# A change to a kernel

A Trainium2 kernel in Tile. Each change is traced through the code before it is run; then its result is given, and at the end why.

## The reference

~~~python
import jax, jax.numpy as jnp
from jax import lax
import numpy as np
D_MODEL = 2048
BATCH = 1
SEQ = 512
DEPTH = 1
HEAD_DIM = 128
N_HEADS_A = D_MODEL // 256
N_KV_A = max(1, N_HEADS_A // 4)
N_HEADS_B = D_MODEL // 256
GRID_W = 64
NA_ROWS = 8
NA_COLS = 16
Q_BLOCK = 128
ROPE_THETA = 10000.0
ROPE_AXIS_DIM = HEAD_DIM // 2
D_FF = -(-(8 * D_MODEL) // (3 * 256)) * 256
NORM_EPS = 1e-6
IN_SPLITS = (
    N_HEADS_A * HEAD_DIM,
    N_KV_A * HEAD_DIM,
    N_KV_A * HEAD_DIM,
    N_HEADS_B * HEAD_DIM,
    N_HEADS_B * HEAD_DIM,
    N_HEADS_B * HEAD_DIM,
    D_MODEL,
    D_MODEL,
)
D_IN = sum(IN_SPLITS)
kernel_name = "hybrid_gqa_natten_gated_encoder_block"
def rms_norm(x, w):
    xf = x.astype(jnp.float32)
    y = xf * lax.rsqrt(jnp.mean(xf * xf, axis=-1, keepdims=True) + NORM_EPS)
    return (y * w.astype(jnp.float32)).astype(x.dtype)
def axial_rope_tables(S):
    t = jnp.arange(S, dtype=jnp.int32)
    row = (t // GRID_W).astype(jnp.float32)
    col = (t % GRID_W).astype(jnp.float32)
    inv = ROPE_THETA ** (-jnp.arange(0, ROPE_AXIS_DIM, 2, dtype=jnp.float32) / ROPE_AXIS_DIM)
    ang = jnp.concatenate([row[:, None] * inv[None], col[:, None] * inv[None]], axis=-1)
    return jnp.cos(ang), jnp.sin(ang)
def apply_rope(x, cos, sin):
    xf = x.astype(jnp.float32).reshape(*x.shape[:-1], HEAD_DIM // 2, 2)
    x0, x1 = xf[..., 0], xf[..., 1]
    c = cos[None, :, None, :]
    s = sin[None, :, None, :]
    out = jnp.stack([x0 * c - x1 * s, x0 * s + x1 * c], axis=-1)
    return out.reshape(x.shape).astype(x.dtype)
def global_gqa(q, k, v):
    B, S, HQ, hd = q.shape
    KVH = k.shape[2]
    G = HQ // KVH
    nb = S // Q_BLOCK
    scale = hd ** -0.5
    qb = q.reshape(B, nb, Q_BLOCK, KVH, G, hd).transpose(1, 0, 2, 3, 4, 5)
    def one_block(qblk):
        s = jnp.einsum('bqkgd,bskd->bkgqs', qblk, k).astype(jnp.float32) * scale
        p = jax.nn.softmax(s, axis=-1).astype(v.dtype)
        return jnp.einsum('bkgqs,bskd->bqkgd', p, v)
    o = lax.map(one_block, qb)
    return o.transpose(1, 0, 2, 3, 4, 5).reshape(B, S, HQ * hd)
def neighbourhood_attention(q, k, v, rpb):
    B, S, H, hd = q.shape
    rows = S // GRID_W
    kr = min(NA_ROWS, rows)
    nk = kr * NA_COLS
    nb = S // Q_BLOCK
    scale = hd ** -0.5
    t = jnp.arange(S, dtype=jnp.int32)
    r = t // GRID_W
    col = t % GRID_W
    rs = jnp.clip(r - kr // 2, 0, rows - kr)
    cs = jnp.clip(col - NA_COLS // 2, 0, GRID_W - NA_COLS)
    key_r = rs[:, None, None] + jnp.arange(kr, dtype=jnp.int32)[None, :, None]
    key_c = cs[:, None, None] + jnp.arange(NA_COLS, dtype=jnp.int32)[None, None, :]
    shape3 = (S, kr, NA_COLS)
    idx = (key_r * GRID_W + key_c).reshape(nb, Q_BLOCK, nk)
    rel_r = jnp.broadcast_to(key_r - r[:, None, None] + (NA_ROWS - 1), shape3).reshape(nb, Q_BLOCK, nk)
    rel_c = jnp.broadcast_to(key_c - col[:, None, None] + (NA_COLS - 1), shape3).reshape(nb, Q_BLOCK, nk)
    qb = q.reshape(B, nb, Q_BLOCK, H, hd).transpose(1, 0, 2, 3, 4)
    def one_block(args):
        qblk, ib, rr, rc = args
        kb = k[:, ib]
        vb = v[:, ib]
        bias = rpb[:, rr, rc].astype(jnp.float32)
        s = jnp.einsum('bqhd,bqnhd->bhqn', qblk, kb).astype(jnp.float32) * scale + bias[None]
        p = jax.nn.softmax(s, axis=-1).astype(v.dtype)
        return jnp.einsum('bhqn,bqnhd->bqhd', p, vb)
    o = lax.map(one_block, (qb, idx, rel_r, rel_c))
    return o.transpose(1, 0, 2, 3, 4).reshape(B, S, H * hd)
def setup_inputs(seed: int = 0) -> dict:
    key = jax.random.key(seed)
    ks = jax.random.split(key, 20)
    f32 = jnp.float32
    D = D_MODEL
    def w(k, shape, fan_in):
        return jax.random.normal(k, shape, f32) * (fan_in ** -0.5)
    def gain(k, shape):
        return 1.0 + 0.05 * jax.random.normal(k, shape, f32)
    return {
        "x": jax.random.normal(ks[0], (BATCH, SEQ, D), f32),
        "c": jax.random.normal(ks[1], (BATCH, D), f32),
        "w_ada": w(ks[2], (DEPTH, D, 6 * D), D) * 0.5,
        "b_ada": 0.02 * jax.random.normal(ks[3], (DEPTH, 6 * D), f32),
        "norm1_w": gain(ks[4], (DEPTH, D)),
        "w_in": w(ks[5], (DEPTH, D, D_IN), D),
        "q_norm_w": gain(ks[6], (DEPTH, HEAD_DIM)),
        "k_norm_w": gain(ks[7], (DEPTH, HEAD_DIM)),
        "nat_rpb": 0.1 * jax.random.normal(ks[8], (DEPTH, N_HEADS_B, 2 * NA_ROWS - 1, 2 * NA_COLS - 1), f32),
        "w_oa": w(ks[9], (DEPTH, N_HEADS_A * HEAD_DIM, D), N_HEADS_A * HEAD_DIM),
        "w_ob": w(ks[10], (DEPTH, N_HEADS_B * HEAD_DIM, D), N_HEADS_B * HEAD_DIM),
        "w_out": w(ks[11], (DEPTH, D, D), D),
        "norm2_w": gain(ks[12], (DEPTH, D)),
        "w_ffn_gate": w(ks[13], (DEPTH, D, D_FF), D),
        "w_ffn_up": w(ks[14], (DEPTH, D, D_FF), D),
        "w_ffn_down": w(ks[15], (DEPTH, D_FF, D), D_FF),
        "final_w": gain(ks[16], (D,)),
    }
def reference(x, c, w_ada, b_ada, norm1_w, w_in, q_norm_w, k_norm_w, nat_rpb,
              w_oa, w_ob, w_out, norm2_w, w_ffn_gate, w_ffn_up, w_ffn_down, final_w):
    B, S, D = x.shape
    cos, sin = axial_rope_tables(S)
    offs = np.cumsum(IN_SPLITS)[:-1].tolist()
    c_act = jax.nn.silu(c)
    for l in range(DEPTH):
        mod = c_act @ w_ada[l] + b_ada[l]
        sh1, sc1, g1, sh2, sc2, g2 = [m[:, None, :] for m in jnp.split(mod, 6, axis=-1)]
        h = rms_norm(x, norm1_w[l]) * (1.0 + sc1) + sh1
        proj = h @ w_in[l]
        qa, ka, va, qb, kb, vb, ga, gb = jnp.split(proj, offs, axis=-1)
        qa = qa.reshape(B, S, N_HEADS_A, HEAD_DIM)
        ka = ka.reshape(B, S, N_KV_A, HEAD_DIM)
        va = va.reshape(B, S, N_KV_A, HEAD_DIM)
        qa = apply_rope(rms_norm(qa, q_norm_w[l]), cos, sin)
        ka = apply_rope(rms_norm(ka, k_norm_w[l]), cos, sin)
        ya = global_gqa(qa, ka, va)
        yb = neighbourhood_attention(
            qb.reshape(B, S, N_HEADS_B, HEAD_DIM),
            kb.reshape(B, S, N_HEADS_B, HEAD_DIM),
            vb.reshape(B, S, N_HEADS_B, HEAD_DIM),
            nat_rpb[l])
        merged = jax.nn.sigmoid(ga) * (ya @ w_oa[l]) + jax.nn.sigmoid(gb) * (yb @ w_ob[l])
        x = x + g1 * (merged @ w_out[l])
        h2 = rms_norm(x, norm2_w[l]) * (1.0 + sc2) + sh2
        ff = (jax.nn.silu(h2 @ w_ffn_gate[l]) * (h2 @ w_ffn_up[l])) @ w_ffn_down[l]
        x = x + g2 * ff
    return rms_norm(x, final_w)
_drawn_inputs = setup_inputs
def setup_inputs(seed=0):
    import zlib
    import numpy as np
    out = dict(_drawn_inputs(seed))
    spreads = {}
    factors = {'b_ada': 3.074,
     'norm1_w': 8.0,
     'q_norm_w': 8.0,
     'k_norm_w': 8.0,
     'nat_rpb': 8.0,
     'norm2_w': 3.782}
    for name, (base, spread) in spreads.items():
        noise = np.random.default_rng([zlib.crc32(name.encode()), seed]).standard_normal(out[name].shape)
        drawn = base * np.exp(spread * noise) if base else spread * noise
        out[name] = __import__('jax').numpy.asarray(drawn.astype(out[name].dtype))
    for name, factor in factors.items():
        out[name] = (out[name] * factor).astype(out[name].dtype)
    return out
~~~

## The kernel

This version passes the check below. Parts that the changes do not touch are left out, as marked.

~~~python
import collections
import contextlib
import functools
import itertools
from contextlib import ExitStack
import numpy as np
import concourse.bass as bass
import concourse.tile as tile
from concourse import mybir
from concourse._compat import with_exitstack
from concourse.masks import make_identity
F32 = mybir.dt.float32
# ... lines 13 to 18 left out
D = 2048
T = 512
NT = T // P
# ... lines 22 to 56 left out
def moving_columns(w, *parts):
    w = w.copy()
    for rows, cols in parts:
        w[rows, cols] = streams_apart(w[rows, cols])
# ... lines 61 to 84 left out
def encoder_block(ctx: ExitStack, tc, xp, xT, c, ada1_w, ada2_w, b_ada, norm1_w, w_in, q_norm_w, k_norm_w, bias,
# ... lines 86 to 99 left out
    def more_buffers(raw, whl):
        wbufs["more"] = {"raw": raw, "whl": whl}
        taken.update({t: -1 - taken[t] for t in ("raw", "whl")})
# ... lines 103 to 113 left out
    dram = ctx.enter_context(tc.tile_pool(name="dram", bufs=1, space=bass.MemoryType.DRAM))
# ... lines 115 to 132 left out
        return ap.rearrange("p (h e i) -> p h i e", e=2, i=n // 2)
    def in_turn(o, n=256):
        return o.rearrange("p (h i e) -> p h i e", e=2, i=n // 2)
    def apart(o, n=256):
        return o.rearrange("p (h i e) -> p h e i", e=2, i=n // 2)
    def mm3(o, lh, ll, rh, rl, start, stop, n=0, **kw):
        if n:
            o, rh, rl = in_turn(o, n), streams(rh, n), streams(rl, n)
        nc.tensor.matmul(o, lh, rh, start=start, stop=False, **kw)
        nc.tensor.matmul(o, lh, rl, start=False, stop=False, **kw)
        nc.tensor.matmul(o, ll, rh, start=False, stop=stop, **kw)
    def unit(w, k0, nk, c0, ncol):
        raw = raw_tile()
        r3 = raw[:, :nk * ncol].rearrange("p (k n) -> p k n", k=nk)
        nc.sync.dma_start(r3, w[k0 * P:(k0 + nk) * P, c0:c0 + ncol].rearrange("(k p) n -> p k n", p=P))
        return raw[:, :nk * ncol], r3
    def wsplit(w, k0, nk, c0, ncol, eng=V):
        raw, _ = unit(w, k0, nk, c0, ncol)
        hi, lo = wtiles()
        split(hi[:, :nk * ncol], lo[:, :nk * ncol], raw, eng)
        v = lambda t: t[:, :nk * ncol].rearrange("p (k n) -> p k n", k=nk)
        return v(hi), v(lo)
    bg = []
    later = []
    soon = []
# ... lines 158 to 164 stand in the diff
    def pump():
        due = [f for n, f in soon if n <= 0]
        soon[:] = [(n - 1, f) for n, f in soon if n > 0]
        for f in due:
            f()
        if later:
            later.pop(0)()
        advance(bg)
        slot()
    def finish():
# ... lines 175 to 181 stand in the diff
            pump()
    def advance(work):
        if work:
            try:
                next(work[0])
            except StopIteration:
                work.pop(0)
                advance(work)
    def form1(ws, c0, g, xs, banks, evac):
        nk = 8 // g
        n = len(xs)
        for k0 in range(0, n, nk):
            m = min(nk, n - k0)
            for w, bs in zip(ws, banks):
                hi, lo = wsplit(w, k0, m, c0, g * P)
                for kk in range(m):
                    xh, xl = xs[k0 + kk]
                    for j in range(g):
                        sl = slice(j * P, (j + 1) * P)
                        mm3(bs[j], hi[:, kk, sl], lo[:, kk, sl], xh, xl, k0 + kk == 0, k0 + kk == n - 1, 256)
                    if kk == m // 2 - 1:
                        slot()
                pump()
        for wi, bs in enumerate(banks):
# ... lines 206 to 248 left out
    p_x = tc.alloc_tile_pool(name="p_x", bufs=1, side="right")
# ... lines 250 to 256 left out
    silu = p_x.tile([P, 1], F32, name="silu")
    S.activation(silu, ones[:, 0:1], AF.Silu)
    zero = lambda: p_x.tile([P, 1], F32, tag="zero", name="zero", bufs=1)
# ... lines 260 to 276 left out
    mod = {"pool": None, "queue": nc.gpsimd, "next": 0, "end": 112}
    fetched = collections.deque()
    behind = tc.keep_in_program_order
    def fetch():
        while mod["pool"] and len(fetched) < 3 and mod["next"] < mod["end"]:
            n = mod["next"]
            w = mod["pool"].tile([P, 1024], F32, tag="mw", name="mw", bufs=3)
            mod["queue"].dma_start(w, ada2_w[n * P:(n + 1) * P, :])
            fetched.append(w)
            mod["next"] += 1
# ... lines 287 to 291 left out
    def ada_acc(bias, done):
        acc = mod["pool"].tile([P, 1024], F32, tag="acc", name="acc", bufs=mod["accs"])
# ... lines 294 to 296 left out
        for k in range(KT):
            fetch()
            part = fetched.popleft()
# ... lines 300 to 309 left out
    def row_sum(acc, q, tag, dst, then=None):
        hl = [mod["pool"].tile([P, 512], F32R, tag="acc" + t, name="acc" + t, bufs=1) for t in "hl"]
        split(*hl, acc[:, q * 512:(q + 1) * 512], pin=behind)
        soon.append((2, lambda: row_products(hl, tag, dst, then)))
    def row_products(hl, tag, dst, then):
# ... lines 315 to 323 left out
        soon.append((2, keep))
    def ada_mod(k0, to):
        halves = [dram.tile([1, 512], F32, name=f"md{k0}{q}") for q in range(2)]
        def columns():
# ... lines 328 to 330 left out
            soon.append((2, lambda: ada_done(y, k0, 4, *to)))
        def done(acc):
            soon.append((1, functools.partial(row_sum, acc, 0, "Y", halves[0])))
            soon.append((4, functools.partial(row_sum, acc, 1, "Y", halves[1], lambda: soon.append((1, columns)))))
        return ada_acc(None, done)
    def ada_gate(col, dst):
        return ada_acc(col, lambda acc: soon.extend((1 + q, functools.partial(row_sum, acc, q, "YT"[q], dst[q]))
                                                    for q in range(2)))
    def rows(dst, src):
        for q in range(4):
            nc.gpsimd.dma_start(dst[:, q * 512:(q + 1) * 512], src[q].partition_broadcast(P).rearrange("p o d -> p (o d)"))
    p_h = tc.alloc_tile_pool(name="p_h", bufs=1, side="left")
    p_q = tc.alloc_tile_pool(name="p_q", bufs=1, side="left")
    st = lambda dt: p_q.tile([P, 512], dt, tag="st", name="st", bufs=2 * NT)
    q_acc = [st(F32) for _ in range(NT)]
    rp = p_q.tile([P, NT, 2, HD], F32, name="rp")
    g_acc = [p_x.tile([P, T], F32, name=f"g_acc{j}") for j in range(12)]
    xnT = [p_h.tile([P, T], F32, tag=f"h{k}l", name=f"xnT{k}") for k in range(KT)]
    sums = [p_x.tile([P, T], F32, name=f"sq_sum{e}") for e in range(2)]
    addends = list(sums)
    for k in range(KT):
# ... lines 352 to 355 left out
        sq = p_x.tile([P, T], F32, tag="sq", name="sq", bufs=5)
# ... lines 357 to 362 left out
        else:
            addends.append(sq)
# ... lines 365 to 368 left out
    call = p_x.tile([P, D], F32, name="call")
    upper = []
    for q in range(4):
# ... lines 372 to 376 left out
        else:
            upper.append((call[:, q * 512:(q + 1) * 512], cb))
# ... lines 379 to 388 left out
    def token_rstd():
        with tc.high_priority():
# ... lines 391 to 397 left out
            r = rsqrt_mean(ssq[:, :NT], D, NT, *(p_x.tile([P, 24], F32, tag=t, name=t, bufs=1) for t in ("first", "second")))
            rb = bank(next(turn))
            for i in range(NT):
                rows_spread[:] = [wide(rb, r[:, i:i + 1], i)]
            rw = p_x.tile([P, T], F32, name="rw")
            spread.append(S.activation(rw, rb, AF.Copy))
# ... lines 404 to 410 left out
    def ada1_part(k, j, y):
        raw = p_x.tile([P, D], F32, tag="raw", name="raw", bufs=3)
# ... lines 413 to 429 left out
    def features(k0, k1):
        with tc.high_priority():
            for k in range(k0, k1):
# ... lines 433 to 435 left out
                hT.append(pair(p_h, f"h{k}", T, 1))
# ... lines 437 to 443 left out
    def ada1_halves(j):
        half = D // 2
        raw = p_x.tile([P, D], F32, tag="raw", name="raw", bufs=3)
# ... lines 447 to 457 left out
        with tc.high_priority():
            with tc.issue_after((scaled(0) if j else rest).ins), tc.issue_after(rest.ins):
                V.scalar_tensor_tensor(raw[:, half:half + P], o, 1.0, ident, op0=ALU.mult, op1=ALU.mult, accum_out=y[:, 1:2])
            if j == 0:
                V.tensor_add(y[:, 0:1], y[:, 0:1], y[:, 1:2])
                first_scale.append(V.tensor_scalar(s1[:, 0:1], y[:, 0:1], n1[:, 0:1], sn[:, 0:1], op0=ALU.mult, op1=ALU.add))
            else:
                first_scale.append(V.scalar_tensor_tensor(t1[:, 0:1], y[:, 0:1], b_sh1[:, 0:1], y[:, 1:2], op0=ALU.add,
# ... lines 466 to 471 left out
    for k1 in range(1, KT + 1):
# ... lines 473 to 486 left out
        if k1 == KT:
            kv = []
            for i in range(NT):
                kv.append(st(F32))
                S.activation(kv[i], kv_b[i], AF.Copy)
        for c0, accs, ends in GROUPS:
            if k1 not in ends:
                continue
            a0 = ends[ends.index(k1) - 1]
            ws = {}
            for k in range(a0, k1, 2):
                m = min(2, k1 - k)
                hi, lo = wsplit(w_in, k, m, c0, 512)
                ws.update({k + e: (hi[:, e], lo[:, e]) for e in range(m)})
            for i, acc in enumerate(accs):
                sl = slice(i * P, (i + 1) * P)
                b = bank(next(turn))
                for k in range(a0, k1):
                    (wh, wl), (hh, hl) = ws[k], hT[k]
                    if accs is q_acc:
                        mm3(b, hh[:, sl], hl[:, sl], wh, wl, k == a0, k == k1 - 1, 256)
                    else:
                        mm3(b, wh[:, sl], wl[:, sl], hh, hl, k == a0, k == k1 - 1, 256)
                if a0 == 0:
                    S.activation(acc, b, AF.Copy)
                else:
                    V.tensor_add(acc, acc, b)
        if k1 < KT:
# ... lines 515 to 521 stand in the diff
            o = aside.tile([P, T], F32, tag="go", name="go")
            S.activation(o, b, AF.Sigmoid)
            nc.scalar.dma_start(dst[j], o)
        return evac
    def gates(dst, base, j0, j1):
        for j in range(j0, j1, 2):
            form1([w_in], base + j * P, 2, hT, [[bank("mm"), bank("mm")]], keep_gate(dst[j:]))
    def half(t, n=2):
        return t.rearrange("p (a q n) -> p a q n", q=2, n=256) if n == 2 else t.rearrange("p (q n) -> p q n", q=2)
    ORDER = (1, 2, 3, 5, 6, 7, 4)
    LATE = (1, 5, 6, 7, 4, 2, 3)
    HALVES = (1,), (2, 3), (5, 6), (7, 4)
    BANK = {1: "mm", 2: "mm", 3: "mm", 5: "mm", 6: "S", 7: "S", 4: "Y"}
    FIRST = {1: "S", 2: "S", 3: "Y", 5: "T", 6: "mm", 7: "mm", 4: "mm"}
    def stirred(b):
        for o in range(0, 4 * P, P):
            last = behind(nc.tensor.transpose(b[:, o:o + P], ident, ident))
        stir_last.append(last.ins)
    stir_last = []
    def after_stir():
        return tc.issue_after(stir_last.pop()) if stir_last else contextlib.nullcontext()
    def form_pool(name, side):
        return tc.alloc_tile_pool(name=name, bufs=1, side=side, reuse_waits="tile")
    def split7(parts, tiles, kinds):
        d = {}
# ... lines 547 to 552 left out
    def wforms(w, k0, c0, turned=False, late=False):
        rt = []
        for a in range(2):
            raw, r3 = unit(w, k0 + 2 * a, 2, c0, 512)
            rt.append((raw, r3[:, :, :256], r3[:, :, 256:]))
# ... lines 558 to 584 left out
    def xforms(pool, s, sa, sb):
# ... lines 586 to 591 left out
        if s == 1:
            put_off.append(late_split)
# ... lines 594 to 598 left out
        d.update({r: tuple(blk(h, n) for h in x56) for n, r in enumerate((5, 6))})
# ... lines 600 to 645 left out
    p_a = tc.alloc_tile_pool(name="p_a", bufs=1, side="right")
# ... lines 647 to 655 left out
    def norm_rope(src, nh, i, r, w, dst):
# ... lines 657 to 659 left out
        a, b, rot = (p_a.tile([P, 512], F32, tag="rt", name="rt", bufs=3) for _ in range(3))
# ... lines 661 to 672 left out
    kT = pair(p_a, "k", 2 * T, 1)
    def rstds(srcs, nh):
        ssq = small.tile([P, 16], F32, tag="ssq16", name="ssq16")[:, :NT * nh]
        for i, src in enumerate(srcs):
            head_ssq(src, nh, ssq[:, nh * i:nh * i + nh])
        r = rsqrt_mean(ssq, HD, NT * nh)
        return [r[:, nh * i:nh * i + nh] for i in range(NT)]
    def normed(srcs, nh, w, dst):
        rs = rstds(srcs, nh)
        for i, r in enumerate(rs):
            norm_rope(srcs[i], nh, i, r, w, dst)
            yield
    def values():
        for i in range(NT):
            v = st(F32R)
            vA.append((v[:, :256], v[:, 256:]))
            split(*vA[i], kv[i][:, 256:])
            if i % 2:
                yield
    vA = []
    q = pair(p_a, "q", 4 * T, 1)
    bg.extend([normed(kv, 2, nw["k"], kT), normed(q_acc, 4, nw["q"], q), values()])
    q1 = [st(F32) for _ in range(NT)]
    p_w = tc.alloc_tile_pool(name="p_w0", bufs=1, side="right")
    mod.update(pool=p_w, end=16, accs=1)
# ... lines 698 to 704 stand in the diff
        o = aside.tile([P, T], F32, tag="y", name="yo")
        S.activation(o.rearrange("p (h e i) -> p h e i", e=2, i=P), apart(yb), AF.Copy)
        nc.scalar.dma_start(y_d[h], o)
    def softmax(pool, src, scale, w, bufs=2):
        mx = small.tile([P, 1], F32, tag="mx", name="mx")
        V.reduce_max(mx, src, axis=AX.X)
        V.tensor_scalar(mx, mx, -scale, None, op0=ALU.mult)
        e = pool.tile([P, 512], F32, tag="e", name="e", bufs=bufs)[:, :w]
        sm = small.tile([P, 1], F32, tag="sm", name="sm")
        S.activation(e.rearrange("p (e i) -> p e i", e=2), src.rearrange("p (i e) -> p e i", e=2), AF.Exp, bias=mx, scale=scale,
                     accum_out=sm)
        rs = small.tile([P, 1], F32, tag="rs", name="rs")
        V.reciprocal(rs, sm)
        V.tensor_scalar(e, e, rs, None, op0=ALU.mult)
        return e
    def att_a(h, q, j, kv):
        kh, kl = (t[:, kv * T:(kv + 1) * T] for t in kT)
        vs = slice(kv * HD, (kv + 1) * HD)
        pts = []
        for i in range(NT):
            if i % 2 == 0:
                pts.append(pair(p_a, "pt", 2 * T, 3))
            sl = slice(j * T + i * P, j * T + (i + 1) * P)
            sc = bank("S")
            mm3(sc, q[0][:, sl], q[1][:, sl], kh, kl, True, True, T)
            e = softmax(p_a, sc, SCALE, T)
            tp = bank("T")
            for k in range(NT):
                nc.tensor.transpose(tp[:, k * P:(k + 1) * P], e[:, k * P:(k + 1) * P], ident)
            hi, lo = (t.rearrange("p (k q) -> p k q", k=NT)[:, :, i % 2 * P:(i % 2 + 1) * P] for t in pts[-1])
            split(hi, lo, tp.rearrange("p (k q) -> p k q", k=NT))
        yb = bank("Y")
        for n, pt in enumerate(pts):
            ys = yb[:, n * 256:(n + 1) * 256]
            for k in range(NT):
                ks = slice(k * 256, (k + 1) * 256)
                mm3(ys, vA[k][0][:, vs], vA[k][1][:, vs], pt[0][:, ks], pt[1][:, ks], k == 0, k == NT - 1, 256)
        keep_y(h, yb)
    for h in range(4):
        att_a(h, q, h, 0)
# ... lines 745 to 759 stand in the diff
    class Cut:
        def __init__(self, tiles, t):
            self.tiles, self.t0 = tiles, t * 256
        def __getitem__(self, ix):
            c = ix[2] if len(ix) > 2 else slice(0, 256)
            return self.tiles[ix[1]][:, self.t0 + c.start:self.t0 + c.stop]
    hs, whole = [], []
    def whole_features(s):
        if s == 0:
            p_o.append(tc.alloc_tile_pool(name="p_o", bufs=1, side="right", reuse_waits="tile"))
        f = (p_o[0].tile([P, 2048], F32, tag="c", name="hc", bufs=1) if s != 1 else
             p_o[0].tile([P, 2048 + 64], F32, tag="whl", name="hw", bufs=1)[:, :2048])
        for k in range(4):
            V.tensor_add(f[:, k * 512:(k + 1) * 512], *hT[4 * s + k])
        whole.append(f)
    def feature_forms(s):
        v = whole[s].rearrange("p (a q t n) -> p a q t n", a=2, q=2, t=2)
        a11, a21, a12, a22 = v[:, 0, :, 0], v[:, 0, :, 1], v[:, 1, :, 0], v[:, 1, :, 1]
        sa = p_o[0].tile([P, 1024], F32, tag="ta", name="sa", bufs=2)
        sb = p_o[0].tile([P, 1024], F32, tag="tb", name="sb", bufs=1)
        (sa0, sa1), (sb0, sb1) = ([t[:, i * 512:(i + 1) * 512].rearrange("p (q n) -> p q n", q=2) for i in range(2)] for t in (sa, sb))
        V.tensor_add(sa0, a21, a22)
        V.tensor_sub(sa1, sa0, a11)
        V.tensor_sub(sb0, a11, a21)
# ... lines 784 to 791 left out
        hs.append(d)
    wf, ff = (lambda n, f=f: functools.partial(f, n) for f in (whole_features, feature_forms))
    FORMS = [None, None, wf(0), wf(1), ff(0), wf(2), ff(1), ff(2), wf(3), ff(3)]
    later.extend(f or (lambda: None) for f in FORMS)
# ... lines 796 to 801 left out
    def gates7(n):
        c = []
        def dst():
            c.append(result())
# ... lines 806 to 820 left out
    wq.release()
    wq = None
    more_buffers(0, 0)
    p_w = tc.alloc_tile_pool(name="p_w", bufs=1, side="right")
    mod.update(pool=p_w, end=80, accs=2)
    mods.extend(ada_mod(k, (s2, b_sc2, n2, t2, b_sh2)) for k in range(4, KT, 4))
    g1_d, g2_d = ([dram.tile([1, 512], F32, name=f"g{n}d{q}") for q in range(4)] for n in (1, 2))
    mods.extend(ada_gate(c * D + q * 512, dst[q:]) for c, dst in ((2, g1_d), (5, g2_d)) for q in (0, 2))
    fetch()
    p_b = tc.alloc_tile_pool(name="p_b", bufs=1, side="right")
    def att_b(h, q, k, v, vs):
        bm = p_b.tile([P, 512], F32, tag="bm", name="bm", bufs=2)
# ... lines 833 to 838 left out
        pt = pair(p_b, "pt", 1024, 2)
        for gs, b2, o in (((1, 2), inner, 512), ((0, 3), edge, 0)):
# ... lines 841 to 844 left out
            s = p_b.tile([P, 512], F32, tag="sb", name="sb", bufs=2)
# ... lines 846 to 850 left out
            e = p_b.tile([P, 512], F32, tag="e", name="e", bufs=3)
# ... lines 852 to 854 left out
                             accum_out=sm[:, n:n + 1])
            V.reciprocal(rs, sm)
            for n in range(2):
                V.tensor_scalar(e[:, n * 256:(n + 1) * 256], e[:, n * 256:(n + 1) * 256], rs[:, n:n + 1], None, op0=ALU.mult)
            tp = bank("T")
            for j, at in enumerate((0, 1, 2, 3) if o else (2, 3, 1, 0)):
                nc.tensor.transpose(tp[:, j * P:(j + 1) * P], e[:, at * P:(at + 1) * P], ident)
            split(*(t[:, o:o + 512] for t in pt), tp)
            slot()
        yb = bank("Y")
        for n, (kk, at, to) in enumerate(((1, slice(5, 7), slice(2, 4)), (0, slice(3, 5), slice(1, 3)),
                                          (2, slice(0, 8, 7), slice(0, 4, 3)), (3, slice(1, 3), slice(0, 2)))):
            mm3(by(yb)[:, to], v[kk][0][:, vs], v[kk][1][:, vs], *(by(t)[:, at] for t in pt), n == 0, n == NT - 1,
                skip_group_check=True)
        o = aside.tile([P, T], F32, tag="y", name="yo")
        for to, src in ((o[:, :320], yb[:, 192:]), (o[:, 320:], yb[:, :192])):
            S.activation(to, src, AF.Copy)
        nc.scalar.dma_start(y_d[8 + h], o)
    def tokens_split(hi, lo, b):
        e_i = lambda t: t.rearrange("p (h e i) -> p h e i", e=2, i=P)
        split(e_i(hi), e_i(lo), apart(b))
    def queries(hi, lo, b):
        tokens_split(hi[:, 64:], lo[:, 64:], b)
        for t in (hi, lo):
            S.activation(t[:, :64], t[:, T:], AF.Copy)
# ... lines 880 to 886 stand in the diff
        form1([w_in], QB + h0 * HD, 2, hT, [[bank("mm"), bank("mm")]], lambda w, j, b: queries(*qs[j], b))
        form1([w_in], KB + h0 * HD, 2, hT, [[bank("mm"), bank("mm")]], lambda w, j, b: tokens_split(*ks[j], b))
        if hp % 2 == 0:
            v = [pair(p_b, "v", 512, NT) for _ in range(NT)]
            for i in range(0, NT, 2):
                vr = raw_tile("vr")
                nc.sync.dma_start(vr.rearrange("p (i n) -> p i n", i=2), v_d[hh][:, i:i + 2])
                for e in range(2):
# ... lines 895 to 907 stand in the diff
    class Tokens:
        def __init__(self, t):
            self.t = t
        def __getitem__(self, ix):
            t, c = divmod(ix[1].start // P, 2)
            return self.t[:, t, c * P:(c + 1) * P]
    def gated(src, dst):
        def evac(w, j, b):
            g = io.tile([P, T], F32, tag="io", name="g")
            nc.sync.dma_start(g, src[j])
            if any(src[j] is t for t in sg_a[:12]):
                S.activation(g, g, AF.Sigmoid)
            V.tensor_mul(dst(j), g, b)
        return evac
    turn = itertools.cycle(("mm", "mm", "S"))
    later.extend([lambda: None] * 3 + [lambda h=h: attended(yT[h], 8 + h, raw_tile("yr")[:, :T]) for h in range(8)])
# ... lines 924 to 936 stand in the diff
        tag = next(turn)
        form1([w_ob], j * P, 2, yT, [[bank(tag), bank(tag)]], gated(sg_b[j:], lambda e: o[e]))
        for e in range(2):
            V.tensor_add(o[e], o[e], oa[j // 2][:, e * 512:(e + 1) * 512])
        mx.append(pair(p_m, f"m{j // 2}", 1024, 1))
        for e in range(2):
            mT.append(tuple(Tokens(half(t)[:, :, e]) for t in mx[-1]))
            (mh, ml), o3 = (t.t for t in mT[-1]), o[e].rearrange("p (t n) -> p t n", t=2)
            if j + 2 < KT:
                split(mh, ml, o3)
# ... lines 947 to 955 stand in the diff
    wq = tc.alloc_tile_pool(name="wq", bufs=1, side="right", reuse_waits="tile")
    x2_d = dram.tile([T, D], F32, name="x2d")
    mod["queue"] = nc.sync
    p_r = tc.alloc_tile_pool(name="p_r", bufs=1, side="right", reuse_waits="tile")
    gate = p_r.tile([P, D], F32, name="gate1")
    xc = {cc: p_r.tile([P, NT, 512], F32, tag=f"x{cc}", name=f"x{cc}") for cc in (3, 2)}
    xn = [None, None, xc[2], p_r.tile([P, NT, 512], F32, tag="n3", name="n3")]
    xc.update({cc: p_r.tile([P, NT, 512], F32, tag=f"x{cc}", name=f"x{cc}") for cc in (0, 1)})
    xn[:2] = xc[0], xc[1]
# ... lines 965 to 975 stand in the diff
        def evac(i, b):
            o = io.tile([P, 512], F32, tag="io", name="ro")
            V.tensor_mul(o, b, g[:, cs])
            eng.tensor_add(x(i, cc), x(i, cc), o)
            if ssq:
                square(x(i, cc), ssq[i][:, cc:cc + 1])
            if keep is not None:
                t0 = i // 2 * 256 + i % 2
                nc.sync.dma_start(keep[t0:t0 + 255:2, cs], x(i, cc))
        return evac
    def w_out_pass(cc, tiles):
        tags = ("mm", "mm", "S", "S") if cc == 0 else ("mm",) * NT
        form2(w_out, cc * 512, mT, lambda i, b: residual(cc, gate, sq2, V if cc == 3 and i % 2 else G,
                                                         lambda i, cc: xc[cc][:, i], x2_d)(i, b), tiles=tiles, tags=tags)
    def norm(tiles):
        for i in tiles:
            r = row_rstd(sq2[i])
            for cc in (2, 3, 0, 1) if i >= 2 else range(4):
                if (i + cc) % 2:
                    S.activation(xn[cc][:, i], xc[cc][:, i], AF.Copy, scale=r)
                else:
                    V.tensor_scalar(xn[cc][:, i], xc[cc][:, i], r, None, op0=ALU.mult)
    turn = itertools.cycle("SST")
    def feature(s, a, t):
        return xn[s][:, 2 * t:2 * t + 2, 2 * a * P:(2 * a + 2) * P].rearrange("p c (q n) -> p q c n", q=2)
    def quarter(h, t):
        return h[:, t * 512:(t + 1) * 512].rearrange("p (q c n) -> p q c n", q=2, c=2)
    def h2_part(s, a, t):
        tp = bank(next(turn))
        for q in range(2):
            for c in range(2):
                o = (2 * q + c) * P
                nc.tensor.transpose(tp[:, o:o + P], xn[s][:, 2 * t + c, (2 * a + q) * P:(2 * a + q + 1) * P], ident)
        for q in range(2):
            k = 4 * s + 2 * a + q
            S.activation(feature(s, a, t)[:, q], tp[:, q * 256:(q + 1) * 256].rearrange("p (c n) -> p c n", c=2),
                         AF.Identity, scale=s2[:, k:k + 1], bias=t2[:, k:k + 1])
        split(*(quarter(h, t) for h in mx[2 * s + a]), feature(s, a, t))
    def first_half():
        for _ in range(4):
            yield
        for s in range(4):
# ... lines 1018 to 1038 stand in the diff
    FU = FT // 4
    f_x = {s: form_pool(f"f{s}", "left") for s in (2, 3)}
    hx = {}
    ff_d = [dram.tile([P, 2048], F32, name=f"ffd{n}") for n in range(FU)]
    parts = [(s, a) for s in (2, 3, 0, 1) for a in range(2)]
    banks = [bank("mm") for _ in range(4)]
    w0 = {}
    def first_products(s, e, t, first, last):
        if (s, e) not in w0:
            w0[s, e] = wsplit(w_gate, 4 * s + 2 * e, 2, 0, 512)
        hi, lo = w0[s, e]
        xh, xl = (half(h)[:, t] for h in mx[2 * s + e])
        for q in range(2):
            for f in range(4):
                fs = slice(f * P, (f + 1) * P)
                mm3(banks[f][:, t * 256:(t + 1) * 256], hi[:, q, fs], lo[:, q, fs], xh[:, q], xl[:, q],
                    first and q == 0, last and q == 1, 256, skip_group_check=True)
    for s in range(SU):
        for e in range(2):
            first_products(s, e, 0, (s, e) == (0, 0), False)
            if s >= 2:
                h2_part(*parts.pop(0), 1)
    for k in [k for k in w0 if k[0] < 2]:
        del w0[k]
    for s in (2, 3, 0, 1):
        for e in range(2):
            first_products(s, e, 1, False, (s, e) == (1, 1))
            if parts:
                h2_part(*parts.pop(0), 1)
                if not parts:
                    dummy = small.tile([P, 1], F32, tag="ssq", name="silu")
# ... lines 1070 to 1076 stand in the diff
            c_p = form_pool("c", "right")
        hx[s] = xforms(f_x[s], s, *(sums[s] if s < 2 else xsums(s)))
    cn = itertools.count()
    def c_tile(dt=F32, name="c"):
        n = next(cn) % 3
        c = (c_p if n else ca).tile([P, 2048], dt, tag=f"c{n}", name=name, bufs=1)
        return c, c.rearrange("p (a t q n) -> p a t q n", a=2, t=2, q=2)
    early = {}
    def ff_pair(unit_, a, hl, queue=nc.gpsimd, pin=lambda ins: ins):
        raw = raw_tile("ffr")
        queue.dma_start(raw, ff_d[unit_][:, a * 1024:(a + 1) * 1024])
        split(*hl, raw, pin=pin)
        return hl
    def first_pairs():
        early[0] = ff_pair(0, 0, [wq.tile([P, 1024], F32R, tag="ta", name=f"e0{t}", bufs=2) for t in "hl"], nc.sync)
        e1, _ = c_tile(F32R, "e1")
        early[1] = ff_pair(0, 1, [e1[:, :1024], e1[:, 1024:]], nc.sync)
    for n in range(FU):
        cs = []
        for w in (w_gate, w_up):
            c, v = c_tile()
            cs.append(c)
            if n == 0 and w is w_gate:
                for f in range(4):
                    S.activation(v[:, f // 2, :, f % 2], banks[f].rearrange("p (t n) -> p t n", t=2), AF.Silu)
# ... lines 1102 to 1116 left out
    for p in (c_p, f_x[1], f_x[0], ca, f_x[3], f_x[2], p_m):
        p.release()
    p_s = form_pool("p_s", "left")
    p_e = form_pool("p_e", "right")
    p_s.tile([P, 16], F32, name="s_edge")
    slots = [[p_s.tile([P, n], F32R, tag=f"s{j}{n}", name=f"s{j}") for n in (4096, 3072)] for j in range(2)]
    areas = [p_s.tile([P, 4096 + 64], F32R, tag=f"a{j}", name=f"a{j}") for j in (1, 0)][::-1]
    slots.append([p_e.tile([P, n + 64], F32R, tag=f"s2{n}", name="s2")[:, 16:16 + n] for n in (3072, 4096)][::-1])
    acc_d = [dram.tile([P, NT, 512], F32, name=f"accd{cc}") for cc in range(4)]
    def acc_tile():
        return p_e.tile([P, NT, 512], F32, tag="acc", name="acc", bufs=2)
# ... lines 1128 to 1168 left out
    def down_group(cc, ss, cl, acc, behind, lead=(), stir=None, late=False, after_lead=False):
# ... lines 1170 to 1237 left out
    for cc in range(4):
# ... lines 1239 to 1242 left out
        if cc == 0:
            xs.pairs.pop(0)
            xs.pairs.pop(1)
            bg.extend(sforms(j, 2 + j) for j in range(3))
# ... lines 1247 to 1249 left out
    def spare(cc):
        def behind(u):
            if cc < 2 and u == 3:
                ahead[8][cc] = ff_pair(8, cc, place(1, cc, 0))
            if cc == 3 and u < 4:
                bg.append(sforms(u - 2, u + 4))
        return behind
    cl = {5: {a: ff_pair(5, a, place(0, a, 0)) for a in range(2)}}
    for cc in range(4):
        acc = acc_tile()
        nc.gpsimd.dma_start(acc, acc_d[cc])
        down_group(cc, (2, 3, 4), cl, acc, spare(cc), stir=None if cc else 2, late=cc > 0)
        nc.gpsimd.dma_start(acc_d[cc], acc)
    f0 = 40
    xr = p_e.tile([P, 3072 + 64], F32, tag="s23072", name="xr")
    xo = [xr[:, :2048].rearrange("p (i n) -> p i n", i=NT)]
    fl = p_e.tile([P, 4096 + 64], F32R, tag="s24096", name="fl")
# ... lines 1267 to 1275 left out
    def late(cc):
        def behind(u):
# ... lines 1278 to 1280 left out
            if cc == 1 and u > 7:
                a = u - 8
                xl_pairs.append(ff_pair(10, a, [fl[:, a * 2048 + e * 1024:a * 2048 + (e + 1) * 1024] for e in range(2)],
                                        pin=tc.keep_in_program_order))
            if u == 7 and due:
                due.pop()()
            if cc == 3 and u == 6:
                xa = p_s.tile([P, 2, NT, 512], F32, tag="s04096", name="xa")
                xb = p_s.tile([P, NT, 512], F32, tag="s03072", name="xb")
                x2.extend((xa[:, 0], xa[:, 1], xb))
            if cc == 3 and u == 7:
                x2.append(p_s.tile([P, NT, 512], F32, tag="s13072", name="xd"))
                gf = p_s.tile([P, 2, D], F32, tag="s14096", name="gf")
                wide2.extend((gf[:, 0], gf[:, 1]))
                rows(wide2[0], g2_d)
# ... lines 1296 to 1305 left out
    due = []
# ... lines 1307 to 1321 left out
    for cc in range(4):
        acc = acc_tile()
        nc.gpsimd.dma_start(acc, acc_d[cc])
        down_group(cc, (6, 7), cl, acc, late(cc), () if cc else (8, 9), late=cc > 1,
                   after_lead=cc == 1)
        due.append(functools.partial(gated_sum, cc, acc))
    due.pop()()
    g2, fw = wide2
    xs = [tuple(Tokens(half(t)[:, :, q]) for t in xl_pairs[a]) for a in range(2) for q in range(2)]
    for cc in range(2, 4):
        wt = p_s.tile([P, 4096 + 64], F32R, tag=f"a{3 - cc}", name=f"w{cc}")
# ... lines 1333 to 1348 left out
    for i in range(NT):
        sl = slice(i * P, (i + 1) * P)
        for cc in range(4):
            final = i == NT - 1 and cc == 3
            for h in range(1 + final):
                b = bank("mm" if (i or cc > 1) and not h else "S")
                hs = slice(h * 256, h * 256 + 256) if final else slice(0, 512)
                for k in range(4):
                    mm3(b[:, hs], xs[k][0][:, sl], xs[k][1][:, sl], *(t[:, hs] for t in wl[cc][k]), k == 0, k == 3,
                        hs.stop - hs.start)
                column(i, cc, b, hs.start, hs.stop - hs.start, last_sq[:, 0:1] if final and h else sq3[i][:, cc:cc + 1])
                if i == NT - 1:
                    V.tensor_mul(x2[cc][:, i, hs], x2[cc][:, i, hs], fw[:, cc * 512 + hs.start:cc * 512 + hs.stop])
        if i < NT - 1:
            r = row_rstd(sq3[i])
            for cc in range(4):
                cs = slice(cc * 512, (cc + 1) * 512)
                V.scalar_tensor_tensor(x2[cc][:, i], x2[cc][:, i], r, fw[:, cs], op0=ALU.mult, op1=ALU.mult)
                (nc.scalar if cc % 2 else nc.sync).dma_start(out[i * P:(i + 1) * P, cs], x2[cc][:, i])
            continue
        with tc.high_priority():
            V.reduce_sum(last_sq[:, 1:2], sq3[i], axis=AX.X)
            V.tensor_scalar(last_sq[:, 1:2], last_sq[:, 1:2], 1.0 / D, EPS, op0=ALU.mult, op1=ALU.add)
            ms = small.tile([P, 24], F32, tag="ms", name="ms")[:, :1]
            V.scalar_tensor_tensor(ms, last_sq[:, 0:1], 1.0 / D, last_sq[:, 1:2], op0=ALU.mult, op1=ALU.add)
            r = inverse_root(ms)
        for cc in (1, 3, 0, 2):
            if cc == 1:
                S.activation(x2[cc][:, i], x2[cc][:, i], AF.Copy, scale=r)
# ... lines 1378 to 1386 stand in the diff
    wp.release()
def kernel(x, c, w_ada, b_ada, norm1_w, w_in, q_norm_w, k_norm_w, nat_rpb, w_oa, w_ob, w_out, norm2_w,
           w_ffn_gate, w_ffn_up, w_ffn_down, final_w):
    import concourse.bacc as bacc
    from concourse.bass_utils import run_bass_kernel_spmd
    f = np.ascontiguousarray
    arrays = {
        "xp": f(token_order(np.asarray(x)[0])[MERGED]), "xT": f(token_order(np.asarray(x)[0]).T), "c": f(c),
        "ada1_w": ada_columns(np.asarray(w_ada)[0]), "ada2_w": mod_columns(np.asarray(w_ada)[0]), "b_ada": f(b_ada),
        "norm1_w": f(norm1_w),
        "w_in": moving_columns(np.asarray(w_in)[0], (slice(D), slice(QA, QB)), (slice(D), slice(VB, GA))), "q_norm_w": f(q_norm_w), "k_norm_w": f(k_norm_w),
        "bias": window_bias(np.asarray(nat_rpb)[0]),
        "w_oa": f(w_oa[0]), "w_ob": f(w_ob[0]), "w_out": streams_apart(np.asarray(w_out)[0]), "norm2_w": f(norm2_w),
        "w_gate": f(w_ffn_gate[0]), "w_up": f(w_ffn_up[0]), "w_down": moving_columns(np.asarray(w_ffn_down)[0], (slice(DFF - 4 * P), slice(D))), "final_w": f(final_w),
        "rope": rope_tables(),
    }
    nc = bacc.Bacc("TRN2", target_bir_lowering=False, num_devices=1, dynamic_dma_scratch_size=1024)
    aps = {n: nc.dram_tensor(f"in_{n}", a.shape, mybir.dt.from_np(a.dtype), kind="ExternalInput").ap()
           for n, a in arrays.items()}
    out = nc.dram_tensor("out_0", (T, D), F32, kind="ExternalOutput").ap()
    with tile.TileContext(nc) as tc:
        encoder_block(tc, **aps, out=out)
    r = run_bass_kernel_spmd(nc, [{f"in_{n}": a for n, a in arrays.items()}], core_ids=[0])
    return grid_order(np.asarray(r.results[0]["out_0"])[np.argsort(LAST)])[None]
~~~

## The check

Each version is built for the chip and then run in the instruction-level simulator with its race detector on. The run must end, and the outputs must be finite and agree with the reference within bounds. A version can fail by a data race, a semaphore race, a deadlock, NaN or inf, wrong values, a read of memory that it has not written, or a refusal by the build. The simulator fills memory that was never written with NaN and refuses most reads of bytes that still belong to an earlier tile. Tile gives a tile its slot at its first write; tiles of one tag take their slots in the order in which the code first writes them, while other ready work may be reordered; a deadlock over slots is found when the kernel is built.

## Change 1, to the kernel above

~~~diff
--- before.py
+++ after.py
@@ -158,7 +158,7 @@
     mods = []
     pace = {"rate": 0.0, "due": 0.0}
     def slot():
-        pace["due"] += pace["rate"]
+        pace["due"] = min(pace["due"] + pace["rate"], 1.5)
         if pace["due"] >= 1 and (fetched or mod["next"] < mod["end"]):
             pace["due"] -= 1
             advance(mods)
@@ -175,7 +175,6 @@
         while fetched or mod["next"] < mod["end"]:
             advance(mods)
         pace["rate"] = 0.0
-        print("L234 before flush()", mod["next"], len(soon), len(mods), pace, len(fetched))
         flush()
     def flush():
         while bg or soon:
@@ -515,7 +514,6 @@
             ada1(k1)
     for j in range(12):
         nc.sync.dma_start(sg_a[j], g_acc[j])
-    print("L626 before p_x.release()", mod["next"], len(soon), len(mods), pace, len(fetched))
     p_x.release()
     def keep_gate(dst):
         def evac(w, j, b):
@@ -698,7 +696,6 @@
     mods.append(ada_mod(0, (s2, b_sc2, n2, t2, b_sh2)))
     pace["rate"] = 0.45
     form2(w_in, QA + 512, hT, lambda i, b: S.activation(q1[i], b, AF.Copy))
-    print("L840 before flush()", mod["next"], len(soon), len(mods), pace, len(fetched))
     flush()
     y_d = [dram.tile([P, T], F32, name=f"y{h}") for h in range(16)]
     def keep_y(h, yb):
@@ -745,15 +742,11 @@
     q = pair(p_a, "q", 4 * T, 1)
     bg.append(normed(q1, 4, nw["q"], q))
     gates(sg_a, GA, 12, 16)
-    print("L892 before finish()", mod["next"], len(soon), len(mods), pace, len(fetched))
     finish()
     for h in range(4):
         att_a(4 + h, q, h, 1)
-    print("L895 before p_w.release()", mod["next"], len(soon), len(mods), pace, len(fetched))
     p_w.release()
-    print("L896 before p_a.release()", mod["next"], len(soon), len(mods), pace, len(fetched))
     p_a.release()
-    print("L897 before p_q.release()", mod["next"], len(soon), len(mods), pace, len(fetched))
     p_q.release()
     p_o = []
     quarters = lambda t: t.rearrange("p (a t q n) -> p a t q n", a=2, t=2, q=2)
@@ -880,7 +873,7 @@
     def attended(hl, h, yr):
         nc.sync.dma_start(yr, y_d[h])
         split(*hl, yr)
-    later.extend([lambda: None] * 4 + [lambda: pace.update(rate=0.6)])
+    later.extend([lambda: None] * 4 + [lambda: pace.update(rate=0.55)])
     for hp in range(4):
         hh, h0 = hp // 2, 2 * hp
         qs, ks = [pair(p_b, "q", T + 64, 3) for _ in range(2)], [pair(p_b, "k", T, 3) for _ in range(2)]
@@ -895,13 +888,11 @@
                     split(*v[i + e], vr[:, e * 512:(e + 1) * 512])
         for j in range(2):
             att_b(h0 + j, qs[j], ks[j], v, slice((hp % 2 * 2 + j) * HD, (hp % 2 * 2 + j + 1) * HD))
-    print("L1061 before p_b.release()", mod["next"], len(soon), len(mods), pace, len(fetched))
     p_b.release()
     p_y, p_ya = (tc.alloc_tile_pool(name=n, bufs=1, side="right", reuse_waits="tile") for n in ("p_y", "p_ya"))
     yT, ya = ([pair(p, f"y{k}", T, 1) for k in range(8)] for p in (p_y, p_ya))
     later.extend(lambda h=h: attended(ya[h], h, raw_tile("yr")[:, :T]) for h in range(8))
     gates(sg_b, GB, 4, 8)
-    print("L1066 before p_h.release()", mod["next"], len(soon), len(mods), pace, len(fetched))
     p_h.release()
     p_m = tc.alloc_tile_pool(name="p_m", bufs=1, side="left")
     oa = [p_m.tile([P, 1024], F32, tag=f"m{j}l", name=f"oa{j}", bufs=1) for j in range(8)]
@@ -924,13 +915,11 @@
     for j in range(0, KT, 2):
         tag = next(turn)
         form1([w_oa], j * P, 2, ya, [[bank(tag), bank(tag)]], gated(sg_a[j:], lambda e: oa[j // 2][:, e * 512:(e + 1) * 512]))
-    print("L1093 before finish()", mod["next"], len(soon), len(mods), pace, len(fetched))
     finish()
-    print("L1094 before p_ya.release()", mod["next"], len(soon), len(mods), pace, len(fetched))
     p_ya.release()
     p_w2 = tc.alloc_tile_pool(name="p_w2", bufs=1, side="left", reuse_waits="tile")
     mod.update(pool=p_w2, end=128)
-    pace["rate"] = 0.6
+    pace["rate"] = 0.7
     mx, mT = [], []
     for j in range(0, KT, 2):
         o = [p_y.tile([P, T], F32, tag="o", name="o", bufs=4) for _ in range(2)]
@@ -947,9 +936,7 @@
             else:
                 V.tensor_copy(mh, o3)
                 V.tensor_sub(ml, o3, mh)
-    print("L1114 before p_y.release()", mod["next"], len(soon), len(mods), pace, len(fetched))
     p_y.release()
-    print("L1115 before p_w.release()", mod["next"], len(soon), len(mods), pace, len(fetched))
     p_w.release()
     aside.release()
     more_buffers(1, 2)
@@ -965,11 +952,11 @@
     sq2 = [small.tile([P, 4], F32, tag=f"sq{i}", name=f"sq{i}", bufs=1) for i in range(NT)]
     x3d = xp.rearrange("(i p) d -> p i d", p=P)
     def load_x(cc):
-        if cc == 0:
-            rows(gate, g1_d)
         nc.sync.dma_start(xc[cc], x3d[:, :, cc * 512:(cc + 1) * 512])
     for cc in range(4):
-        later.extend([lambda: None] * (2 if cc == 0 else 3))
+        later.extend([lambda: None] * (2 if cc < 2 else 3))
+        if cc == 1:
+            later.append(lambda: rows(gate, g1_d))
         later.append(functools.partial(load_x, cc))
     def residual(cc, g, ssq, eng, x, keep=None):
         cs = slice(cc * 512, (cc + 1) * 512)
@@ -1018,21 +1005,19 @@
             for a in range(2):
                 h2_part(s, a, 0)
                 yield
+    pace["rate"] = 0.6
     for cc in range(2):
         w_out_pass(cc, range(NT))
     pace["rate"] = 0.35
     for cc in (2, 3):
         w_out_pass(cc, (0, 1))
-    print("L1201 before finish()", mod["next"], len(soon), len(mods), pace, len(fetched))
     finish()
     norm((0, 1))
     bg.append(first_half())
     for cc in (2, 3):
         w_out_pass(cc, (2, 3))
-    print("L1206 before flush()", mod["next"], len(soon), len(mods), pace, len(fetched))
     flush()
     norm((2, 3))
-    print("L1208 before p_w2.release()", mod["next"], len(soon), len(mods), pace, len(fetched))
     p_w2.release()
     wbufs["at"] = 16
     SU = KT // 4
@@ -1070,7 +1055,6 @@
                     behind(S.activation(dummy, ones[:, 0:1], AF.Silu))
         if s not in f_x:
             sums = {0: xsums(0, raw_tile("sa"), raw_tile("sb")), 1: xsums(1)}
-            print("L1252 before p_r.release()", mod["next"], len(soon), len(mods), pace, len(fetched))
             p_r.release()
             ca = form_pool("ca", "right")
             f_x.update({n: form_pool(f"f{n}", "right") for n in (0, 1)})
@@ -1378,9 +1362,7 @@
             else:
                 V.tensor_scalar(x2[cc][:, i], x2[cc][:, i], r, None, op0=ALU.mult)
             (nc.scalar if cc == 1 else nc.sync).dma_start(out[i * P:(i + 1) * P, cc * 512:(cc + 1) * 512], x2[cc][:, i])
-    print("L1595 before p_s.release()", mod["next"], len(soon), len(mods), pace, len(fetched))
     p_s.release()
-    print("L1596 before p_e.release()", mod["next"], len(soon), len(mods), pace, len(fetched))
     p_e.release()
     wq.release()
     io.release()
~~~

### Trace

1. The diff, in order.
   - `slot()`: `pace["due"]` is now capped at 1.5.
   - All `print` lines go. They touch no buffer.
   - The `later` entry that sets the rate for the `att_b` phase gives 0.55 instead of 0.6.
   - The rate for the `w_ob` loop is 0.7 instead of 0.6.
   - `rows(gate, g1_d)` leaves `load_x(0)` and becomes its own `later` entry before `load_x(1)`. The blanks before `load_x(1)` drop from 3 to 2.
   - `pace["rate"] = 0.6` is set before the first two `w_out` passes.
   - Names touched include DRAM tiles `g1_d`, SBUF tile `gate`, pool tags `mw`, `acc`, `acch`/`accl`, and banks `Y` and `T` through the moved background work. No shape or index changes.

2. Prints. The arguments were `mod["next"]`, `len(soon)`, `len(mods)`, `pace` and `len(fetched)`. None of them advances a generator or pops a queue, so the removals are inert.

3. The old meaning of `due`. In `slot()` the sum grew even when the guard `fetched or mod["next"] < mod["end"]` was false. `finish()` zeroes only the rate. A surplus therefore carried over to the next phase and gave one advance per slot there. The cap removes that surplus, so everything with a deadline by pump count has to be recounted.

4. Phase with `end=80`. `mod["next"]` runs from 16 to 80, so 64 parts at `KT` = 16 per accumulator: `ada_mod` for 4, 8, 12, and `ada_gate` for the first half of `g1_d`.
   - Each `form1` over `hT` has k0 = 0, 4, 8, 12, with one middle `slot()` and one `pump()` each: 8 slots. Two per `hp` give 16, and two `att_b` calls add 4. Four trips give 80 slots, less about 9 before the rate entry is popped at the fifth pump.
   - `gates(sg_b, GB, 4, 8)` adds 16, and the eight `w_oa` forms with n = 8 add 4 each, 32.
   - About 119 slots at 0.55 is 65 advances, against 71 before. 64 are needed, and a small shortfall is taken up by the loop in `finish()`.

5. Could that loop start a third `acc` tile before `row_sum` of the first is traced? `accs=2`, and one accumulator spans 16 advances, about 29 slots at 0.55. `row_sum(acc, 1, ...)` is due at the fifth pump after `done`. The loop would have to run more than a whole accumulator in one burst; step 4 leaves it a few parts at most. The slower pace separates these tiles further than the old 0.6 did.

6. State at `w_ob`. The last gate's `soon` entries are emptied by `flush()` in `finish()`. The `later` list is empty too: 8 + 3 + 8 entries against 8 pumps in `gates` and 16 in `w_oa`. Pool `p_w2` and `end=128` then cover parts 80 to 127. The second half of `g1_d` is the accumulator of parts 80 to 95.

7. When is the second half of `g1_d` written? `w_ob` has 8 forms over `yT` with k0 = 0, 4: 4 slots and 2 pumps each, so 32 slots and 16 pumps.
   - With `due` at 1.5 on entry, slot 1 gives min(2.2, 1.5), one advance, 0.5 left. The sixteenth advance falls at slot 22. With `due` at 0 it falls at slot 23.
   - Slot 22 is the `slot()` at the end of pump 11. `ada_gate` puts q = 1 in `soon` with n = 2, so `row_sum` runs at pump 14, `row_products` at 17 and `keep` at 20.
   - The body of `ada_acc` is left out. If the end of the generator costs one more advance, slot 24 or 25 applies, and `keep` comes at pump 21.

8. When is it read? The new list is two blanks, `load_x(0)`, two blanks, `rows`, `load_x(1)`. `rows` is popped at the sixth pump of `w_out`, pump 22 overall. Pumps 20 and 21 come first, and even at pump 22 `pump()` runs its `due` functions before `later.pop(0)()`. The old place, pump 19, would have come too early under the cap. In the old code about 7 surplus advances put the sixteenth at slot 16, with `keep` at pump 17, before 19; the count agrees with a passing version.

9. Does `gate` have its writer before its first reader? `V.tensor_mul(o, b, g[:, cs])` in `residual` runs at the evacuation of `w_out_pass(0, range(NT))`. `form2` is left out. The raw tiles hold 1024 columns where printed (`wforms` takes two k tiles of 512, `form1` four of 256), so 16 k tiles at 512 columns make 8 units. With a pump per unit, as in `form1`, the evacuation follows pump 8 and `rows` stands at 6. A pump per two units would give only 4 and put the read before the write; no printed line shows that. This remains the open point.

10. The x loads. Old positions: `load_x` at pumps 3, 7, 11, 15. New: 3, then 4 and 5 blank, 6 `rows`, 7 `load_x(1)`, then 11 and 15. They are unchanged, so `xc[cc]` is written where it was. Correction to step 8's scope: `load_x(0)` no longer touches `gate`, so only `rows` has the `g1_d` deadline.

11. The queue for `rows` is still `nc.gpsimd`. Its DMAs wait on the writes of `g1_d` by traced dependency. The GpSimd adds in `residual` come after the multiply that needs `gate` anyway, so no cycle forms. A DMA from DRAM into SBUF is legal there.

12. The rest of parts 96 to 127. About 22 advances happen in `w_ob` and the rest in the `w_out` passes at 0.6 and 0.35. What is left is taken by `finish()` before `norm((0, 1))`, and `flush()` empties `soon` before `p_w2.release()`. Of the 48 parts, even 16 slots for the first two passes leave about 11 for `finish()`, all in the last accumulator. The first accumulator's `row_sum` is traced long before, so two `acc` slots suffice. `g2_d` is read much later.

13. `acch`/`accl` have one buffer and `row_sum` of q = 1 precedes `row_products` of q = 0 in the code. The relative pump offsets (1 and 2, or 1 and 4) are untouched; only where they fall among other work moves. In `w_ob` and `w_out` the printed banks are `mm` and `S`, and also `T` in `first_half` after `finish()`, so a product's wait for `Y` or `T` meets no new holder there.

14. Weighing. No certain fault appears on the printed lines. The riskiest new access is `rows(gate, g1_d)`, bounded below by `keep` at pump 20 or 21 and above by the first `residual`. The order inside `pump()` and the list `[2 blanks, load, 2 blanks, rows]` close the lower side; the upper side rests on 8 pumps per pass. If that were wrong, the first failure would be a read of unwritten memory. The forecast is a pass.

Verdict before the run: it passes the check (chance of passing: 80 in 100).

### Result

The version passed the check. It also gave the right result on a Trainium2 chip.

## Why change 1 passed

A near version produced NaN or inf:

~~~text
NonfiniteError: g1d2_5910 has 65536 nan elements, 100%
~~~

From that version to this one:

~~~diff
--- before.py
+++ after.py
@@ -920,5 +920,5 @@
     p_w2 = tc.alloc_tile_pool(name="p_w2", bufs=1, side="left", reuse_waits="tile")
     mod.update(pool=p_w2, end=128)
-    pace["rate"] = 0.6
+    pace["rate"] = 0.7
     mx, mT = [], []
     for j in range(0, KT, 2):
@@ -953,9 +953,9 @@
     x3d = xp.rearrange("(i p) d -> p i d", p=P)
     def load_x(cc):
-        if cc == 0:
-            rows(gate, g1_d)
         nc.sync.dma_start(xc[cc], x3d[:, :, cc * 512:(cc + 1) * 512])
     for cc in range(4):
-        later.extend([lambda: None] * (2 if cc == 0 else 3))
+        later.extend([lambda: None] * (2 if cc < 2 else 3))
+        if cc == 1:
+            later.append(lambda: rows(gate, g1_d))
         later.append(functools.partial(load_x, cc))
     def residual(cc, g, ssq, eng, x, keep=None):
@@ -1006,4 +1006,5 @@
                 h2_part(s, a, 0)
                 yield
+    pace["rate"] = 0.6
     for cc in range(2):
         w_out_pass(cc, range(NT))
~~~

The place most easily broken is the read of `g1_d` by `rows(gate, g1_d)`. Tile orders a DRAM read only after writes already traced, so `keep` for each piece must be traced first; this rule comes from the code and the message.

The near version already has the cap of 1.5 but keeps 0.6 in the `w_ob` loop and `rows` inside `load_x(0)`. From `due` = 1.5, the sixteenth advance falls at slot 26, in pump 13. `row_sum` for `g1_d[2]` then runs at pump 15, `row_products` at 18 and `keep` at 21 (22 for `g1_d[3]`). `load_x(0)` is popped at pump 19, so the broadcast reads an unwritten tile. The message names `g1d2` with 65536 NaN elements, which is 128 rows of 512: the `partition_broadcast(P)` view.

Here two lines close it. `pace["rate"] = 0.7` brings the sixteenth advance to slot 23 from `due` = 1.5, so `keep` comes at pumps 19 and 20; from `due` = 0 it is slot 24, with `keep` at pumps 20 and 21. `later.append(lambda: rows(gate, g1_d))` stands sixth in the list, at pump 22. One extra advance to end the left-out `ada_acc` body moves the last `keep` to pump 21, or to pump 22 from `due` = 0, where `pump()` still runs it before `later.pop(0)()`. Before the cap, about 7 surplus advances put `keep` at pump 17, ahead of 19.

The trace in hindsight. The forecast was right, and for the right reason. Steps 7 and 8 decided it: they recount the last `keep` to pump 20 or 21 against the read at 22, and step 8 says the old place at pump 19 would be too early under the cap, which the near run confirms. Step 7 has a false count: it applies the cap at slot 1 only. The cap also clips 1.6 to 1.5 at slot 4 and at every third slot after it, so the sixteenth advance falls at slot 23 from `due` = 1.5 and at slot 24 from 0, not at 22 and 23, and one extra advance means slot 25 or 26. Slot 23 comes before pump 12, so the pumps for `keep` stay at 19 and 20 from 1.5, and the order against pump 22 holds in every case. Steps 7, 9 and 12 rest partly on left-out lines: the body of `ada_acc`, and the pumps in `form2`. The pass settles the doubt of step 9: `gate` is written before the first `residual` reads it. The exact pump count of `form2` stays unprinted.

To carry over. When a change caps or slows the pacing of background generators, recount the pump at which each DRAM piece's write is traced, through every `soon` delay, against the pump at which the `later` list reads it.
